# A change to a kernel

A Trainium2 kernel in raw Bass. Each change is traced through the code before it is run; then its result is given, and at the end why.

## The inputs

From the reference program:

~~~python
D_MODEL = 1024
BATCH = 1
SEQ = 256
DEPTH = 1
CHUNK = 64
D_CONV = D_MODEL
CONV_WIDTH = 31
SSM_EXPAND = 2
D_INNER = SSM_EXPAND * D_MODEL
HEAD_DIM = 64
N_SSM_HEADS = D_INNER // HEAD_DIM
D_STATE = 128
N_GROUPS = 4
SSM_CONV_WIDTH = 4
D_XBC = D_INNER + 2 * N_GROUPS * D_STATE
D_FF = ((8 * D_MODEL // 3 + 255) // 256) * 256
IN_COLS = 2 * D_CONV + D_INNER + D_XBC + N_SSM_HEADS + 2 * D_MODEL
NORM_EPS = 1e-6
LN_EPS = 1e-5
DEPTH_2 = 2
N_MIXERS = 2
A_HEADS = 8
A_DK = 128
A_DV = 128
A_CONV = 5
A_W = A_HEADS * A_DK
A_VW = A_HEADS * A_DV
A_CONV_CH = 2 * A_W + A_VW
A_IN = 2 * A_W + 2 * A_VW + 4 * A_HEADS
B_HEADS = 4
B_DK = 128
B_DV = 256
B_RANK = 16
B_TAU = 16.0
B_KW = B_HEADS * B_DK
B_VW = B_HEADS * B_DV
B_IN = 2 * B_KW + 2 * B_VW + 2 * B_RANK
D_FF_2 = 4 * D_MODEL
DEEPNORM_ALPHA = (2 * DEPTH_2) ** 0.25
DEEPNORM_BETA = (8 * DEPTH_2) ** -0.25
RMS_EPS = 1e-6
N_A_LAYERS = (DEPTH_2 + 1) // 2
N_B_LAYERS = DEPTH_2 // 2
F32 = jnp.float32
def setup_inputs(seed=0):
    out = dict(first_inputs(seed))
    for name, value in second_inputs(seed + 1).items():
        if name != "x":
            out[name + "_2"] = value
    return out
def setup_inputs(seed=0):
    import zlib
    import numpy as np
    out = dict(_drawn_inputs(seed))
    spreads = {}
    factors = {'b_ada_mix': 5.066,
     'conv_dw_b': 8.0,
     'conv_ln_w': 3.951,
     'conv_ln_b': 8.0,
     'ssm_conv_b': 8.0,
     'd_skip': 8.0,
     'ssm_norm_w': 2.867,
     'b_ada_ffn': 4.08,
     'a_norm_g_2': 8.0,
     'b_gate_b_2': 5.967,
     'b_norm_g_2': 8.0}
    for name, (base, spread) in spreads.items():
        noise = np.random.default_rng([zlib.crc32(name.encode()), seed]).standard_normal(out[name].shape)
        drawn = base * np.exp(spread * noise) if base else spread * noise
        out[name] = __import__('jax').numpy.asarray(drawn.astype(out[name].dtype))
    for name, factor in factors.items():
        out[name] = (out[name] * factor).astype(out[name].dtype)
    return out
~~~

## The kernel

This version passes the check below. Parts that the changes do not touch are left out, as marked.

~~~python
import math
from contextlib import ExitStack
import concourse.bass as bass
from concourse import mybir
F32 = mybir.dt.float32
F32R = mybir.dt.float32r
I32 = mybir.dt.int32
ALU = mybir.AluOpType
ACT = mybir.ActivationFunctionType
P = 128
T = 256
NT = T // P
D = 1024
DT = D // P
KT = 8
COLS = 256
D_INNER = 2048
NH = 32
NG = 4
# ... lines 20 to 23 left out
CW = 31
# ... lines 25 to 33 left out
class Chain:
    def __init__(self, eng, sem):
        self.eng, self.sem, self.n, self.off = eng, sem, 0, 0
    def link(self, ins):
        self.tick(ins)
        self.wait()
# ... lines 40 to 42 left out
    def wait(self, back=0):
        self.eng.wait_ge(self.sem, self.n - back + self.off)
    def loop(self, j, per, times):
        self.start, self.per, self.times = self.n, per, times
        self.off = j * per
    def done(self):
        assert self.n - self.start == self.per, (self.n - self.start, self.per)
        self.n, self.off = self.start + self.per * self.times, 0
class Section:
    def __init__(self, name, src, nb, kts=(KT,), lo="vector"):
        self.name, self.src, self.nb, self.kts = name, src, nb, list(kts)
# ... lines 54 to 56 left out
def program(nc, a, out):
# ... lines 58 to 63 left out
    w_in = a["w_in"][0]
    a_in = a["a_w_in_2"][0]
    b_in = a["b_w_in_2"][0]
    OFF_Z, OFF_XBC = 2 * D, 2 * D + D_INNER
    OFF_DT = OFF_XBC + D_INNER + 2 * NG * P
    OFF_G = OFF_DT + NH
    A_QKV, A_Z = 3 * D, 3 * D
    A_BA = A_Z + D
    B_QK, B_V, B_R = D, D, 2 * D
    B_GL = 3 * D
    SECS = [
        Section("conv_b", cols(w_in, D), 4),
        Section("conv_a", cols(w_in, 0), 4),
        Section("xbc", cols(w_in, OFF_XBC), 12, lo="gpsimd"),
        Section("z", cols(w_in, OFF_Z), 8, lo="gpsimd"),
        Section("g", cols(w_in, OFF_G), 8, lo="gpsimd"),
        Section("conv_out", cols(a["w_conv_out"][0], 0), 4),
        Section("ssm_out", a["w_ssm_out"][0], 8, (8, 8)),
        Section("w_out", cols(a["w_out"][0], 0), 4, lo="gpsimd"),
        Section("ffn_in", pairs(a["w_ffn_in"][0], 0, D_FF), 22),
        Section("ffn_down", a["w_ffn_down"][0], 16, FF_CHUNKS),
        Section("a_qkv", cols(a_in, 0), 12, lo="gpsimd"),
        Section("a_z", cols(a_in, A_Z), 4, lo="gpsimd"),
# ... lines 87 to 89 left out
        Section("b_qk", cols(b_in, 0), 4),
        Section("b_v", cols(b_in, B_V), 4),
        Section("b_r", cols(b_in, B_R), 4),
# ... lines 93 to 96 left out
    SEC = {s.name: s for s in SECS}
    for k in ("conv_b", "conv_a", "xbc", "z", "g", "conv_out", "ssm_out", "w_out", "ffn_in", "a_qkv"):
        SEC[k].flat = True
    ADA_PLAN = {"conv_b": (1, 1, 1, 1), "conv_a": (1, 1, 1, 1), "ssm_out": (0, 1, 1, 1, 1, 0, 0, 0),
                "ffn_in": (0, 1, 0, 1, 0, 1, 0, 1) + (0,) * 14}
    ADA_FIRST = [("w_ada_mix", b) for b in range(8)]
    ADA_REST = [("w_ada_ffn", b) for b in range(8)] + [("w_ada_mix", b) for b in range(8, 12)] + \
        [("w_ada_ffn", b) for b in range(8, 12)]
    order = [("ada", n) for n in range(len(ADA_FIRST))]
    w = t = o = 0
    before = None
    for s in SECS:
        s.pos, s.ada = [], []
        s.g0, s.w0, s.t0, s.o0 = len(order), w, t, o
        s.ahead = before is not None and before.lo == s.lo
        if before:
            before.next = s
        for b in range(s.nb):
# ... lines 115 to 117 left out
            for _ in range(ADA_PLAN.get(s.name, (0,) * s.nb)[b]):
                s.ada[b].append(sum(k == "ada" for k, _ in order))
                order.append(("ada", s.ada[b][-1]))
        w, t, o = w + s.nb, t + 2 * s.nb, o + 2 * s.nb // s.chunks
        before = s
# ... lines 123 to 130 stand in the diff
        assert b_.flat or not any(a_.ada[-4:])
    def place(s, b, u):
        return s.pos[b] if s.flat else s.g0 + u
    def kt_of(s, u):
        return s.kts[u % s.chunks]
    def over_blocks(eng, s, body, chain=None, per=0):
        if s.flat:
            for b in range(s.nb):
                body(b, b % 4, b == s.nb - 1, b // 4)
            return
        turns = (s.nb - 1) // 4
        if turns:
            with eng.Fori(0, turns) as j:
                if chain:
                    chain.loop(j, per, turns)
                for u in range(4):
                    body(4 * j + u, u, False, j)
                if chain:
                    chain.done()
        for b in range(4 * turns, s.nb):
            body(b, b % 4, b == s.nb - 1, turns)
    with ExitStack() as ctx:
# ... lines 153 to 158 left out
        def sem(name):
            return ctx.enter_context(nc.semaphore(name))
# ... lines 161 to 167 left out
        maskf = at("maskf", 96, [P, 3 * P])
# ... lines 169 to 171 left out
        ident = at("ident", 101, [P, P])
        ones = maskf[:, P:2 * P]
        par = at("par", 102, [P, 768])
# ... lines 175 to 182 left out
        dtb = small("dtb", 2 * NH)
        gab = small("gab", 64)
        dtt = small("dtt", 2 * NH)
        dat = small("dat", 2 * NH)
        spt = [small(f"spt{i}", 64) for i in range(4)]
        dsk = small("dsk", 32 + 16)
        AR = 108
        def ar(name, tile, shape, dt=F32):
            return at(name, AR + tile, shape, dt)
        UP = ar("UP", 0, [P, DT, T + CW - 1])
# ... lines 193 to 201 left out
        DATH = ar("DATH", 21, [P, 2 * NH], F32R)
        DATL = ar("DATL", 21.25, [P, 2 * NH], F32R)
        NEG = ar("NEG", 94, [P, P])
        ADA2A = ar("ADA2A", 78, [P, 2 * D])
        ES = ar("ES", 84, [P, 4, 3 * P])
        CT = ar("CT", 38, [P, DT, T])
        ADAG = ar("ADAG", 54, [P, D])
# ... lines 209 to 214 stand in the diff
        NR = ar("NR", 96, [P, 2, T])
        HIDH = ar("HIDH", 0, [P, 32, T], F32R)
        HIDL = ar("HIDL", 32, [P, 32, T], F32R)
# ... lines 218 to 220 left out
        pm = psum("pm", [P, 4, 512])
        landed = [sem(f"landed{i}") for i in range(4)]
        raw_used = sem("raw_used")
        ada_used = sem("ada_used")
        hi_ready = sem("hi_ready")
# ... lines 226 to 235 stand in the diff
                                                   ("xc", "mean", "sq", "sum", "std", "t", "hh", "hl"))
        ln_ok, full_ok, conv_ok, o_ok = sem("ln_ok"), sem("full_ok"), sem("conv_ok"), sem("o_ok")
        evac_a = sem("evac_a")
# ... lines 239 to 241 left out
        rows, prow = [], {}
        def param(name, ap, n):
            prow[name] = sum(r[1] for r in rows)
# ... lines 245 to 251 stand in the diff
        param("conv_ln_w", vec(a["conv_ln_w"][0]), 8)
        param("conv_ln_b", vec(a["conv_ln_b"][0]), 8)
        param("conv_dw_b", vec(a["conv_dw_b"][0]), 8)
        param("ssm_conv_b", vec(a["ssm_conv_b"][0]), 24)
        param("ssm_norm_w", vec(a["ssm_norm_w"][0]), 16)
        param("norm_ffn_w", vec(a["norm_ffn_w"][0]), 8)
        param("final_norm_w", vec(a["final_norm_w"]), 8)
        param("ssm_conv_w", a["ssm_conv_w"][0].rearrange("w (t p) -> (w t) p", p=P), SW * 24)
        param("conv_dw_w", a["conv_dw_w"][0].rearrange("w (t p) -> (w t) p", p=P), CW * DT)
        param("a_conv", a["a_conv_2"][0].rearrange("w (t p) -> (w t) p", p=P), AW * 24)
        param("a_norm_g", a["a_norm_g_2"], 1)
        param("b_norm_g", vec(a["b_norm_g_2"][0]), 2)
        param("gate_b", a["b_gate_b_2"][0].rearrange("d (t p) -> (d t) p", p=P), 8)
        for k in ("ln1_g", "ln1_b", "ln2_g", "ln2_b"):
            param(k, a[k + "_2"].rearrange("l (t p) -> (l t) p", p=P), 16)
        NPAR = sum(n for _, n in rows)
        NPT = -(-NPAR // P)
        assert NPT <= 6
        def pc(name, i, n=1):
            return par[:, ds(i + prow[name], n)]
        pieces, r0 = [], 0
        for ap, n in rows:
            done = 0
            while done < n:
                m = min(n - done, P - (r0 + done) % P)
                pieces.append((ap[done:done + m, :], (r0 + done) % P, (r0 + done) // P, m))
                done += m
            r0 += n
        def bcast(v, n):
            return bass.AP(tensor=v.tensor, offset=v.offset, ap=[[0, P], [1, n]])
        def ada_src(name, b):
            w = a[name][0].rearrange("(k p) c -> p k c", p=P)
            if b < 8:
                return w[:, b, 0:2 * D]
# ... lines 286 to 292 stand in the diff
                elif gb >= 4:
                    kind, n = order[gb - 4]
                    if kind == "w":
                        sp.wait_ge(raw_used, 2 * (n + 1))
                    else:
                        sp.wait_ge(ada_used, n + 1)
            def load_ada(n):
                name, b = (ADA_FIRST + ADA_REST)[n]
                gb = ADA_AT[n]
                slot_free(gb, None)
                dst = raw[:, gb % 4].rearrange("p k c -> p (k c)")
# ... lines 304 to 311 stand in the diff
                k = kt_of(s, u)
                if s.name == "ffn_in":
                    src = s.src(2 * j + u // 2, u % 2)
                elif s.chunks == 1:
                    src = s.src(b)
                else:
                    pair = 2 * j + u // 2 if s.chunks == 2 else j
                    k0 = sum(s.kts[:u % s.chunks])
                    src = s.src.rearrange("(k p) c -> p k c", p=P)[:, k0:k0 + k, ds(pair * COLS, COLS)]
# ... lines 321 to 328 stand in the diff
            eng.wait_ge(landed[gb % 4], 16 * (gb // 4 + 1) + (0 if s.flat else 4 * (b - u)))
        def split_hi(act, s, b, u, h):
            k = kt_of(s, u)
            if h == 0:
                landed_wait(act, s, b, u)
            tt = 2 * b + s.t0 + h
            act.wait_ge(w_used, tt + 1)
            act.activation(whi[:, (s.t0 + 2 * u + h) % 4, 0:k], raw[:, place(s, b, u) % 4, 0:k, h * P:h * P + P],
                           ACT.Copy).then_inc(hi_ready, 1)
        def split_lo(v, s, b, u, h):
            k = kt_of(s, u)
            slot = (s.t0 + 2 * u + h) % 4
            if h == 0:
                landed_wait(v, s, b, u)
            v.wait_ge(w_used, 2 * b + s.t0 + h + 1)
            v.wait_ge(hi_ready, 2 * b + s.t0 + h + 1)
            v.tensor_tensor(wlo[:, slot, 0:k], raw[:, place(s, b, u) % 4, 0:k, h * P:h * P + P],
                            whi[:, slot, 0:k].bitcast(F32), ALU.subtract).then_inc(raw_used, 1)
        def split_section(eng, split, s, evac, chain=None, per=0, extra=None):
            ahead = s.hi_ahead if split is split_hi else s.lo_done
            next_ahead = s.next and s.next.name != "ffn_in" and (split is split_hi or s.next.ahead)
            if split and not ahead:
                if split is split_lo:
# ... lines 352 to 354 left out
            def body(b, u, last, j):
                for h in range(2):
                    if split and not last:
# ... lines 358 to 365 left out
            over_blocks(eng, s, body, chain, per)
# ... lines 367 to 376 left out
        def pe_first(pe, s, rhs, ready, b, u, j):
            hi_part, lo_part = ready
            for h in range(2):
                pe.wait_ge(hi_ready, 2 * b + s.t0 + h + 1)
                pe.wait_ge(raw_used, 2 * (b + s.w0) + h + 1)
                if s.name == "ffn_in":
                    pe.wait_ge(evac_a, 2 * (2 * j + u // 2) + EV["ffn_in"] + h - 1)
# ... lines 384 to 399 left out
        def pe_section(pe, s, rhs, tok_major=False, free=None, ready=None, after=None):
            pe.wait_ge(acc_free, s.o0 + 4)
            block_ = pe_block(pe, s, rhs, tok_major, free, ready)
            def body(b, u, last, j):
                block_(b, u, last, j)
                if after:
                    after(b)
            over_blocks(pe, s, body)
        def pe_block(pe, s, rhs, tok_major=False, free=None, ready=None):
            def body(b, u, last, j, only=(0, 1)):
# ... lines 410 to 463 left out
        norm_list = [("mix", 0, X), ("conv", 1, ACC), ("ffn", 0, X), ("final", 0, X), ("ln1_0", 1, X), ("ln2_0", 1, X),
                     ("ln1_1", 1, X), ("ln2_1", 1, X)]
        NORM = {}
        for n, (name, mean, src) in enumerate(norm_list):
            NORM[name] = (n, mean, sum(m for _, m, _ in norm_list[:n]), src)
        HN = {"mix": 0, "ffn": 1, "final": 2, "gdn": 3, "ln1_0": 4, "ln2_0": 5, "gla": 6, "ln1_1": 7, "ln2_1": 8}
        FULL = {"mix": 0, "final": 1, "ln1_0": 2, "ln2_0": 3, "ln1_1": 4}
        BEFORE = {"ffn": "w_out", "final": "ffn_down", "ln1_0": "a_out", "ln2_0": "mlp2_0", "ln1_1": "b_out",
                  "ln2_1": "mlp2_1"}
        def src_ready(eng, name, k):
            if name == "mix":
# ... lines 475 to 479 left out
        def norm_pe(pe, name):
            n, mean, nm, src = NORM[name]
            if mean:
                for k in range(DT):
                    src_ready(pe, name, k)
                    m = pe.matmul(pm[:, 0, 0:T], ones, src[:, k], start=k == 0, stop=k == DT - 1)
                m.then_inc(n_mean, 1)
            sq = SQ[name]
            for k in range(DT):
                pe.wait_ge(n_sq, 8 * n + k + 1)
                m = pe.matmul(pm[:, 1, 0:T], ones, sq[:, k], start=k == 0, stop=k == DT - 1)
            m.then_inc(n_sum, 1)
        def norm_act(act, name, shift, dst=None, between=None):
            n, mean, nm, src = NORM[name]
            sq = SQ[name]
            act.preload_act_table_set("natural_log_exp_and_others")
            for k in range(DT):
                if mean:
                    act.wait_ge(n_xc, 8 * nm + k + 1)
                else:
                    src_ready(act, name, k)
                act.activation(sq[:, k], src[:, k], ACT.Square).then_inc(n_sq, 1)
            act.wait_ge(n_sum, n + 1)
            inv_sqrt(act, NR[:, 1], pm[:, 1, 0:T], D, 1 if mean else 0, n_std)
            if between:
                between()
            for k in range(DT):
                act.wait_ge(n_t, 8 * n + k + 1)
                if name == "conv":
                    act.activation(H[:, k], sq[:, k], ACT.Silu, bias=shift(k)).then_inc(u_s, 1)
                    act.wait_ge(u_s, k + 1)
                    act.activation(UH[:, k], H[:, k], ACT.Copy).then_inc(u_hi, 1)
                else:
                    d_ = (HH if dst is None else dst)[:, k]
                    if shift is None:
                        act.activation(d_, sq[:, k], ACT.Copy).then_inc(n_hh, 1)
                    else:
                        act.activation(d_, sq[:, k], ACT.Identity, bias=shift(k)).then_inc(n_hh, 1)
# ... lines 518 to 523 left out
        def norm_dve(v, name, scale, shift, between=None):
            n, mean, nm, src = NORM[name]
            sq = SQ[name]
            if mean:
                v.wait_ge(n_mean, nm + 1)
                for k in range(DT):
                    v.scalar_tensor_tensor(src[:, k], pm[:, 0, 0:T], -1.0 / D, src[:, k], ALU.mult, ALU.add)\
                     .then_inc(n_xc, 1)
            v.wait_ge(n_std, n + 1)
            for k in range(DT):
                v.scalar_tensor_tensor(sq[:, k], src[:, k], scale(k), NR[:, 1], ALU.mult, ALU.mult).then_inc(n_t, 1)
            if name == "ln2_1":
                return
            if between:
                between()
            for k in range(DT):
                if name == "conv":
                    v.wait_ge(u_hi, k + 1)
                    v.tensor_tensor(UL[:, k], H[:, k], UH[:, k].bitcast(F32), ALU.subtract).then_inc(u_lo, 1)
                    continue
                v.wait_ge(n_hh, 8 * HN[name] + k + 1)
                if shift is None:
                    v.tensor_tensor(HL[:, k], sq[:, k], HH[:, k].bitcast(F32), ALU.subtract).then_inc(n_hl, 1)
                else:
                    v.scalar_tensor_tensor(HL[:, k], sq[:, k], shift(k), HH[:, k].bitcast(F32), ALU.add, ALU.subtract)\
                     .then_inc(n_hl, 1)
# ... lines 550 to 555 left out
        def mod_col(i):
            return lambda k: MOD[:, i + k:i + k + 1]
        def par_col(name, i=0):
            return lambda k: pc(name, i + k)
        SQX = ar("SQX", 72, [P, DT, T])
        SQ = {name: SQX for name in NORM}
        SQ["mix"], SQ["conv"] = ACC, CT
# ... lines 563 to 598 left out
        gw = ar("gw", 49, [NH, 2, 512])
        glt = ar("glt", 53, [NH, T])
        BH = ar("BH", 54, [P, 2, T])
        QKH = ar("QKH", 56, [P, 2, T])
        VH = ar("VH", 58, [P, NT, T])
        DD = ar("DD", 60, [P, 2, 2, T])
# ... lines 605 to 614 stand in the diff
        u_s, u_hi, u_lo = sem("u_s"), sem("u_hi"), sem("u_lo")
        xbc_ok = sem("xbc_ok")
        xs_t, xs_ok, cb_p, cb_ok = sem("xs_t"), sem("xs_ok"), sem("cb_p"), sem("cb_ok")
        seg_p, e_ok, m_ok, y_p, y_ok = (sem(k) for k in ("seg_p", "e_ok", "m_ok", "y_p", "y_ok"))
# ... lines 619 to 644 left out
        cs = small("cs", 8)
        cum = small("cum", 2 * NH)
# ... lines 647 to 649 left out
        EV = {"xbc": 0, "ffn_in": 24, "a_qkv": 46, "mlp1_0": 70, "mlp1_1": 102}
# ... lines 651 to 664 left out
        def ffn_in_pe(pe):
            s = SEC["ffn_in"]
            def free(b, u, h, j):
                m = 2 * j + u // 2
                if u % 2 == 0:
                    pe.wait_ge(evac_a, 2 * m + EV["ffn_in"] + h - 1)
                else:
                    pe.wait_ge(acc_free, 4 * m + s.o0 + 2 * h + 2)
            def rest_sums3(b):
                if b == 10:
                    pe.wait_ge(rest_part, 3)
                    pe.wait_ge(mod1_ok, 1)
                    for i in range(8):
                        m = pe.matmul(pm[:, 3, i:i + 1], ADAG[:, i * P:i * P + P], ones[:, 0:1], start=True, stop=True)
                    m.then_inc(rest_sum, 1)
            pe_section(pe, s, hrhs, free=free, after=rest_sums3, ready=(lambda k: pe.wait_ge(n_hh, 8 * HN["ffn"] + k + 1),
                                                                lambda k: pe.wait_ge(n_hl, 8 * HN["ffn"] + k + 1)))
        @block.gpsimd
        def _(pool):
            c = Chain(pool, gchain)
            c.link(pool.memset(ident[:], 0.0))
            c.link(pool.affine_select(out=ident[:].bitcast(F32R), in_=ident[:], compare_op=ALU.not_equal, fill=1.0, base=0,
# ... lines 687 to 691 left out
            for m in (maskf, maskb, slo, suo):
                c.link(pool.memset(m[:], 1.0))
            tri(maskf[:, 0:P], -1, 1, 0)
            tri(maskf[:, 2 * P:], -1, 1, 0)
# ... lines 696 to 699 left out
            c.link(pool.memset(NEG[:], -1e30))
            tri(NEG[:], 1, -1, -1)
            pool.nop().then_inc(masks, 1)
# ... lines 703 to 708 stand in the diff
            lo_section(SEC["g"])
            pool.wait_ge(ylo, 16)
            for lv in range(7):
# ... lines 712 to 742 left out
            pool.wait_ge(n_hl, 8 * HN["ln2_0"] + 8)
# ... lines 744 to 763 left out
                    pool.tensor_tensor(half(qd, 1), half(f, 1), edge(f, 0, b - 1), ALU.subtract).then_inc(dd_ok, 1)
                c.done()
            norm_pool(pool, "ln1_1", par_col("ln1_b", 8), X)
# ... lines 767 to 788 stand in the diff
            def conv_b(b, u, h, j):
                tile_done(act, SEC["conv_b"], b, h)
                act.activation(G[:, ds(2 * b + h, 1)], acc[:, out_slot(SEC["conv_b"], u, h), 0:T], ACT.Sigmoid)\
                   .then_inc(acc_free, 1)
            split_section(act, split_hi, SEC["conv_b"], conv_b)
            def a_more(b):
                if b == 0:
                    act.preload_act_table_set("natural_log_exp_and_others")
                    act.wait_ge(dt_in, 16 * 8)
                    act.activation(dtb[:, NH:], dtb[:, NH:], ACT.Exp).then_inc(ez, 1)
                    act.activation(gab[:, 16:32], gab[:, 16:32], ACT.Exp).then_inc(ez, 1)
# ... lines 800 to 802 left out
            split_section(act, split_hi, SEC["conv_a"], None, extra=a_more)
            def conv_first(s, dst, w, bias):
                def evac(b, u, h, j):
                    tile_done(act, s, b, h)
                    act.activation(dst[:, ds(2 * b + h, 1)], acc[:, out_slot(s, u, h), 0:T], ACT.Identity,
                                   scale=pc(w[0], 2 * b + h + w[1]), bias=pc(bias, 2 * b + h) if bias else 0.0)\
# ... lines 809 to 814 left out
            split_section(act, split_hi, SEC["xbc"], conv_first(SEC["xbc"], XBC, ("ssm_conv_w", 3 * 24), "ssm_conv_b"),
# ... lines 816 to 822 left out
            def xbc_silu(quad):
                act.wait_ge(acc_free, SEC["xbc"].o0 + 4 + 4 * quad + 4)
                act.activation(XBC[:, 4 * quad:4 * quad + 4], XBC[:, 4 * quad:4 * quad + 4], ACT.Silu).then_inc(xbc_ok, 1)
# ... lines 826 to 849 left out
            split_section(act, split_hi, SEC["z"], table_evac(SEC["z"], Z, ACT.Silu), extra=z_more)
            def decay(q):
                for u in range(2):
# ... lines 853 to 855 left out
                    act.activation(pm[:, u, T:3 * P], pm[:, u, T:3 * P], ACT.Exp, bias=cum[:, NH + h:NH + h + 1])\
# ... lines 857 to 864 left out
            act.preload_act_table_set("natural_log_exp_and_others")
# ... lines 866 to 868 left out
            for q in range(16):
                b = q // 2 + 1
                split_hi(act, SEC["g"] if b < 8 else SEC["conv_out"], b % 8, b % 4, q % 2)
# ... lines 872 to 887 left out
                if q == 14:
                    for k in range(DT):
                        act.wait_ge(n_t, 8 * NORM["conv"][0] + k + 1)
                        act.activation(CT[:, k], CT[:, k], ACT.Silu, bias=pc("conv_ln_b", k)).then_inc(u_s, 1)
# ... lines 892 to 896 left out
            def conv_more(b):
                if b == 0:
                    y_square(3)
                    act.activation(G[:, 0:8], G[:, 0:8], ACT.Sigmoid).then_inc(cg_ok, 1)
                    act.preload_act_table_set("natural_log_exp_and_others")
# ... lines 902 to 904 left out
                elif b == 2:
                    act.wait_ge(w_used, SEC["conv_out"].t0 + 4)
                    for k in range(16):
                        if k % 4 == 0:
                            act.wait_ge(yn, k // 4 + 1)
                        act.activation(YH[:, k], XBC[:, k], ACT.Copy, scale=pc("ssm_norm_w", k)).then_inc(yhi, 1)
                    act.activation(G[:, 8:16], G[:, 8:16], ACT.Sigmoid).then_inc(sgate_ok, 1)
            split_section(act, split_hi, SEC["conv_out"], None, extra=conv_more)
# ... lines 913 to 917 left out
            split_section(act, split_hi, SEC["ssm_out"], None, extra=merged_hi)
# ... lines 919 to 921 left out
            split_section(act, split_hi, SEC["w_out"], None)
            def ffn_hi():
                for h in range(2):
                    split_hi(act, SEC["ffn_in"], 0, 0, h)
                act.wait_ge(mod_ok, 1)
            norm_act(act, "ffn", mod_col(24), between=ffn_hi)
            def ffn_gate(b, u, h, j):
                if u % 2 == 0:
                    tile_done(act, SEC["ffn_in"], b, h)
                    q = (u // 2) * 2 + h
                    act.wait_ge(acc_free, 2 * b + SEC["ffn_in"].o0 + 2 * h - 2)
                    act.activation(TMP[:, q], acc[:, out_slot(SEC["ffn_in"], u, h), 0:T], ACT.Silu)\
# ... lines 934 to 937 left out
            def qkv_first(b, u, h, j):
                s = SEC["a_qkv"]
                tile_done(act, s, b, h)
                act.activation(QKV[:, 2 * b + h], acc[:, out_slot(s, u, h), 0:T], ACT.Copy,
                               scale=pc("a_conv", 2 * b + h + 2 * 24)).then_inc(evac_a, 1)
            def qkv_silu(b):
                act.wait_ge(acc_free, SEC["a_qkv"].o0 + 4 + 2 * b + 2)
                act.activation(QKV[:, 2 * b:2 * b + 2], QKV[:, 2 * b:2 * b + 2], ACT.Silu).then_inc(qkv_ok, 2)
# ... lines 946 to 966 left out
            def z_more(b):
# ... lines 968 to 978 left out
                elif b < 3:
                    r = KSQ if b == 2 else SQX
                    act.wait_ge(qk_sum, b)
                    act.preload_act_table_set("natural_log_exp_and_others")
# ... lines 983 to 986 left out
            split_section(act, split_hi, SEC["a_z"], table_evac(SEC["a_z"], ZA, ACT.Silu), extra=z_more)
# ... lines 988 to 991 left out
            id8 = bass.AP(tensor=ident[:].tensor, offset=ident[:].offset, ap=[ident[:].ap[0], [0, 8], [1, P]])
# ... lines 993 to 997 left out
            def head_scale(l, u):
                r = HR[:, 2 * l:2 * l + 2]
                act.wait_ge(hn_p, l + 1)
                if u == 0:
                    act.preload_act_table_set("natural_log_exp_and_others")
# ... lines 1003 to 1014 left out
            for g in range(2):
# ... lines 1016 to 1036 left out
                for u in range(2):
                    act.wait_ge(vna_ok, 2 * g + u + 1)
                    for hh, h in enumerate(heads(2 * g + u)):
# ... lines 1040 to 1051 left out
            for h in range(2):
                split_hi(act, SEC["a_out"], 0, 0, h)
            for u in range(2):
                head_hi(2 + u)
            split_section(act, split_hi, SEC["a_out"], None)
            norm_act(act, "ln1_0", par_col("ln1_b"))
            def mlp(k):
# ... lines 1059 to 1066 left out
                split_section(act, split_hi, s, relu)
                split_section(act, split_hi, SEC[f"mlp2_{k}"], None)
                norm_act(act, f"ln2_{k}", par_col("ln2_b", 8 * k), X if k else None)
            mlp(0)
            def l2_act(i, size):
                act.preload_act_table_set("natural_log_exp_and_others")
# ... lines 1073 to 1085 left out
            split_section(act, split_hi, SEC["b_qk"], b_qk)
            split_section(act, split_hi, SEC["b_v"], b_v)
            split_section(act, split_hi, SEC["b_r"], table_evac(SEC["b_r"], RG, ACT.Silu))
            act.wait_ge(gl_p, 1)
            act.activation(glt[:], pm[0:NH, 2, 0:T], ACT.Copy).then_inc(gl_ok, 1)
# ... lines 1091 to 1109 left out
            split_section(act, split_hi, SEC["b_out"], None)
            norm_act(act, "ln1_1", par_col("ln1_b", 8))
# ... lines 1112 to 1116 left out
                act.wait_ge(ot_ok, 2 * tk + 2)
                act.dma_start(out[0].rearrange("(t p) d -> p t d", p=P)[:, tk], XOUT[:, tk]).then_inc(out_sem, 16)
        @block.vector
        def _(v):
# ... lines 1121 to 1131 stand in the diff
                    ins = v.tensor_scalar(dst, src, cs[:, k:k + 1], None, ALU.mult)
                else:
                    ins = v.scalar_tensor_tensor(dst, src, cs[:, k:k + 1], dst, ALU.mult, ALU.add)
                if free:
                    ins.then_inc(ada_used, 1)
                else:
                    c.link(ins)
            for n, (name, b) in enumerate(ADA_FIRST):
                v.wait_ge(landed[n % 4], 16 * (n // 4 + 1))
# ... lines 1141 to 1158 stand in the diff
                gb = ADA_AT[n8]
                v.wait_ge(landed[gb % 4], 16 * (gb // 4 + 1))
                v.wait_ge(ada_used, n8)
                r = raw[:, gb % 4].rearrange("p k c -> p (k c)")
# ... lines 1163 to 1168 left out
            def b_more(b):
                for n in SEC["conv_b"].ada[b]:
                    ada_rest(n - 8)
            split_section(v, split_lo, SEC["conv_b"], None, extra=b_more)
            def conv_a(b, u, h, j):
                tile_done(v, SEC["conv_a"], b, h)
                v.tensor_tensor(UP[:, ds(2 * b + h, 1), CW - 1:], acc[:, out_slot(SEC["conv_a"], u, h), 0:T],
# ... lines 1176 to 1192 left out
            def steps():
                v.wait_ge(dt_p, 1)
                v.wait_ge(dt_in, 16 * 8)
                for tk in range(NT):
                    c.link(v.tensor_tensor(spt[0][:, tk * NH:tk * NH + NH], pm[:, 2, tk * NH:tk * NH + NH],
                                           dtb[:, 0:NH], ALU.add))
                c.link(v.scalar_tensor_tensor(spt[1][:], spt[0][:], -1.0, spt[0][:], ALU.mult, ALU.max))
                v.nop().then_inc(sp_x, 1)
            def log_decays():
                v.wait_ge(ez, 1)
                for tk in range(NT):
                    c.link(v.scalar_tensor_tensor(dat[:, tk * NH:tk * NH + NH], dtt[:, tk * NH:tk * NH + NH], -1.0,
                                                  dtb[:, NH:], ALU.mult, ALU.mult))
# ... lines 1206 to 1208 left out
                c.link(v.tensor_copy(dsk[0:64, NH:], dsk[0:64, 0:NH:2]))
                c.link(v.tensor_copy(dsk[64:P, NH:], dsk[64:P, 1:NH:2]))
                v.nop().then_inc(dat_ok, 1)
            def a_more(b):
                if b == 0:
                    steps()
                elif b == 2:
                    softplus(0, spt[0][:, 0:2 * NH], dtt[:])
# ... lines 1217 to 1221 left out
            split_section(v, split_lo, SEC["conv_a"], conv_a, extra=a_more)
            v.wait_ge(ada_used, 8 + 8)
            v.nop().then_inc(rest_part, 1)
            TAPS = [(i, w_) for tiles in ((0, 1, 2, 3), (4, 5), (6, 7)) for w_ in range(CW) for i in tiles]
            tapped, sums, late = {}, {}, []
            def taps(n):
                for _ in range(min(n, len(TAPS))):
                    i, w_ = TAPS.pop(0)
                    src, at_ = UP[:, i, w_:w_ + T], slice(i % 2 * T, i % 2 * T + T)
                    sum_ = acc[:, 2, at_] if late else pm[:, i // 2 % 2, at_]
                    wt = pc("conv_dw_w", i + w_ * DT)
                    if w_ == 0:
# ... lines 1234 to 1236 left out
                        c.tick(v.tensor_scalar(sum_, src, wt, pc("conv_dw_b", i), ALU.mult, ALU.add))
                    else:
                        c.wait(c.n - tapped[i])
                        c.tick(v.scalar_tensor_tensor(ACC[:, i] if w_ == CW - 1 else sum_, src, wt, sums.get(i, sum_),
                                                      ALU.mult, ALU.add))
                    tapped[i], sums[i] = c.n, sum_
            def conv_rest(s, dst, w, shifts):
                def evac(b, u, h, j):
# ... lines 1245 to 1247 left out
                    for n, (tap, sh) in enumerate(shifts):
# ... lines 1249 to 1251 left out
                        ins = v.scalar_tensor_tensor(d_, x_, pc(w, i + 24 * tap), d_, ALU.mult, ALU.add)
# ... lines 1253 to 1260 left out
            def xbc_more(b):
                taps(2)
                if b == 3:
                    v.wait_ge(cum_p, 1)
                    v.wait_ge(lnd_ok, 1)
                    v.tensor_tensor(cum[:], dtt[:], pm[:, 2, 0:2 * NH], ALU.subtract).then_inc(bias_ok, 1)
                    v.wait_ge(rest_sum, 1)
                    c.link(v.tensor_tensor(MOD[:, 24:40], pm[:, 3, 0:16], pc("b_ada_ffn", 0, 16), ALU.add))
                    c.link(v.scalar_tensor_tensor(MOD[:, 32:40], MOD[:, 32:40], 1.0, pc("norm_ffn_w", 0, 8), ALU.add,
# ... lines 1270 to 1286 left out
            def y_out(q):
                v.wait_ge(y_p, 2 * q + 2)
                yt, half = XBC[:, q], y_bank(q)
                v.scalar_tensor_tensor(half, yt, dsk[:, NH + q:NH + q + 1], half, ALU.mult, ALU.add).then_inc(y_ok, 1)
# ... lines 1291 to 1293 left out
            for q in range(16):
# ... lines 1295 to 1312 left out
                elif q == 15:
                    v.wait_ge(raw_used, 2 * SEC["conv_out"].w0)
# ... lines 1315 to 1321 left out
            def conv_out(b, u, h, j):
                tile_done(v, SEC["conv_out"], b, h)
# ... lines 1324 to 1326 left out
                v.tensor_tensor(H[:, i], acc[:, out_slot(SEC["conv_out"], u, h), 0:T], G[:, i], ALU.mult)\
# ... lines 1328 to 1387 left out
            def ffn_lo():
                v.wait_ge(raw_used, 2 * SEC["ffn_in"].w0)
# ... lines 1390 to 1392 left out
            def ffn_up(b, u, h, j):
                s = SEC["ffn_in"]
                if u % 2 == 1:
# ... lines 1396 to 1398 left out
                    v.wait_ge(evac_a, EV["ffn_in"] + 4 * j + 2 * (u // 2) + h + 1)
# ... lines 1400 to 1434 left out
            def decay_sides(h):
# ... lines 1436 to 1440 left out
                v.tensor_scalar(GM[:, 2 * h + 1], maskf[:, 0:P], gcol(gd, 0, 1, h), None, ALU.mult).then_inc(gm_l, 1)
# ... lines 1442 to 1498 left out
            def head_lo(l):
                v.wait_ge(n_hh, 8 * HN["gdn"] + 2 * l + 2)
                v.tensor_tensor(HL[:, 2 * l:2 * l + 2], H[:, 2 * l:2 * l + 2], HH[:, 2 * l:2 * l + 2].bitcast(F32),
                                ALU.subtract).then_inc(n_hl, 2)
            for u in range(2):
                beta_side(u, u)
            for g in range(2):
# ... lines 1506 to 1540 left out
                for u in range(2):
                    l = 2 * g + u
                    v.wait_ge(s1_p, l + 1)
                    for hh, h in enumerate(heads(l)):
# ... lines 1545 to 1552 left out
                for u in range(2):
                    l = 2 * g + u
                    v.wait_ge(r_p, l + 1)
                    for hh, h in enumerate(heads(l)):
# ... lines 1557 to 1561 left out
                for u in range(2):
                    l = 2 * g + u
                    v.wait_ge(s2_p, l + 1)
                    for hh, h in enumerate(heads(l)):
# ... lines 1566 to 1572 left out
            for h in range(2):
                split_lo(v, SEC["a_out"], 0, 0, h)
# ... lines 1575 to 1581 left out
            split_section(v, split_lo, SEC["a_out"], residual(SEC["a_out"], None))
            norm_dve(v, "ln1_0", par_col("ln1_g"), par_col("ln1_b"))
            def mlp(k):
# ... lines 1585 to 1594 left out
                split_section(v, split_lo, s, lo, c, 8)
                s2 = SEC[f"mlp2_{k}"]
                v.wait_ge(full_ok, 8 * FULL[f"ln1_{k}"] + 8)
                split_section(v, split_lo, s2, residual(s2, None))
                norm_dve(v, f"ln2_{k}", par_col("ln2_g", 8 * k), par_col("ln2_b", 8 * k))
            mlp(0)
            for name in ("b_qk", "b_v", "b_r"):
                split_section(v, split_lo, SEC[name], None)
            c.link(v.memset(onet[:], 1.0))
            v.wait_ge(lg_p, 1)
            for d in range(2):
                for k in range(4):
                    i = 4 * d + k
                    c.tick(v.tensor_scalar(LA[:, i], acc[:, i // 2, (i % 2) * T:(i % 2) * T + T], pc("gate_b", i), None, ALU.add))
# ... lines 1609 to 1622 left out
            with v.Fori(0, B_HEADS) as h:
# ... lines 1624 to 1627 left out
                id2 = bass.AP(tensor=ident[:].tensor, offset=ident[:].offset, ap=[ident[:].ap[0], [0, 2], [1, P]])
# ... lines 1629 to 1657 left out
            for k in range(8):
                c.tick(v.scalar_tensor_tensor(H[:, k], H[:, k], pc("b_norm_g", k % 2), RG[:, k], ALU.mult, ALU.mult))
# ... lines 1660 to 1662 left out
            split_section(v, split_lo, SEC["b_out"], residual(SEC["b_out"], None))
            norm_dve(v, "ln1_1", par_col("ln1_g", 8), par_col("ln1_b", 8))
            mlp(1)
        @block.tensor
        def _(pe):
# ... lines 1668 to 1673 stand in the diff
                    d_, tk = 2 * q + i // 2, i % 2
                    m = pe.transpose(acc[:, q, i * P:i * P + P], XIN[:, tk, d_ * P:d_ * P + P], ident[:])
                m.then_inc(xt_p, 1)
            pe.wait_ge(par_in, 16 * len(pieces))
            for bk in range(2):
                for i in range(4 * bk, min(4 * bk + 4, NPT)):
                    n = min(P, NPAR - P * i)
                    m = pe.transpose(pm[:, bk, (i % 4) * P:(i % 4) * P + n], PRW[0:n, i, :], ident[0:n, 0:n])
                m.then_inc(par_t, 1)
            def ada_sums(n, src, done, i0=0):
# ... lines 1684 to 1690 stand in the diff
                return (lambda k: pe.wait_ge(n_hh, 8 * HN[name] + k + 1),
                        lambda k: pe.wait_ge(n_hl, 8 * HN[name] + k + 1))
            pe_section(pe, SEC["conv_b"], hrhs, ready=h_parts("mix"))
            def small_tok(w_, src, done):
                pe.wait_ge(dt_in, 16 * 8)
                for tk in range(NT):
                    for k in range(DT):
                        m = pe.matmul(pm[:, 2, tk * NH:tk * NH + NH], src[:, k, tk * P:tk * P + P], w_[:, k],
                                      start=k == 0, stop=k == DT - 1)
                m.then_inc(done, 1)
            pe.wait_ge(full_ok, 8 * FULL["mix"] + 8)
            small_tok(ws1, H, dt_p)
            pe_section(pe, SEC["conv_a"], hrhs)
            def xbc_more(b):
                if b == 2:
                    pe.wait_ge(dat_ok, 1)
                    pe.matmul(pm[:, 2, 0:2 * NH], maskf[:, 0:P], dat[:], start=True, stop=True).then_inc(cum_p, 1)
# ... lines 1708 to 1710 left out
            def xs_turn(g_, tk):
                pe.wait_ge(xbc_ok, 3 + g_)
                pe.wait_ge(xs_ok, 2 * g_ + tk)
                for i in range(4):
                    m = pe.transpose(pm[:, 3, i * P:i * P + P], XBC[:, 4 * g_ + i, tk * P:tk * P + P], ident[:])
# ... lines 1716 to 1734 left out
            twice = maskf[:, 0:P].bitcast(F32R)
# ... lines 1736 to 1738 left out
            def decays(q):
# ... lines 1740 to 1743 left out
                for u in range(2):
# ... lines 1745 to 1749 left out
                    for n, dat_ in enumerate((DATH, DATL)):
                        d0, d1 = every(dat_[:, h:h + 1]), every(dat_[:, NH + h:NH + h + 1])
                        pe.matmul(pm[:, u, 0:2 * P], d0, maskf[:, 0:2 * P].bitcast(F32R), start=n == 0, stop=False, **kw)
                        pe.matmul(tail, d1, twice, start=False, stop=False, **kw)
                    pe.matmul(diag, ident[:].bitcast(F32R), never, start=False, stop=True, **kw).then_inc(seg_p, 1)
# ... lines 1755 to 1771 left out
            for q in range(16):
# ... lines 1773 to 1777 left out
                elif q == 10:
                    pe.wait_ge(xs_ok, 8)
                    pe.wait_ge(conv_ok, 1)
                    for k in range(DT):
                        m = pe.matmul(pm[:, 3, 0:T], ones, ACC[:, k], start=k == 0, stop=k == DT - 1)
                    m.then_inc(n_mean, 1)
                elif q == 12:
                    pe.wait_ge(n_sq, 8 * NORM["conv"][0] + 8)
                    for k in range(DT):
                        m = pe.matmul(pm[:, 3, 0:T], ones, CT[:, k], start=k == 0, stop=k == DT - 1)
# ... lines 1788 to 1791 left out
            def y_sums(b):
                if b == 0:
                    pe.wait_ge(ysq, 4)
                    for gi in range(NG):
                        for k in range(4):
                            m = pe.matmul(pm[:, gi // 2, (gi % 2) * T:(gi % 2) * T + T], ones, Z[:, 4 * gi + k],
                                          start=k == 0, stop=k == 3)
                    m.then_inc(ysum, 1)
            pe_section(pe, SEC["conv_out"], urhs, ready=(lambda k: pe.wait_ge(u_hi, k + 1),
# ... lines 1801 to 1817 left out
            def gates(b):
                if b == 0:
                    pe.wait_ge(n_t, 8 * NORM["final"][0] + 8)
                    small_tok(ws2, SQX, ba_p)
# ... lines 1822 to 1825 left out
            for q in range(4):
                for i in range(4):
                    s_ = 4 * q + i
                    o_ = pm[:, q, i * P:i * P + P]
                    pe.matmul(o_, LF[:, s_], maskf[:, 0:P], start=True, stop=False)
                    m = pe.matmul(o_, LB[:, s_], maskb[:, P:2 * P], start=False, stop=True)
                m.then_inc(eg_p, 1)
            def rows(b):
                if b == 0:
                    pe.wait_ge(ee_a, 1)
                    for i, (side, tk, d) in enumerate(((slo[:, 0:P], 0, 0), (suo[:, 0:P], 1, 1), (maskf[:, 0:P], 1, 0),
# ... lines 1837 to 1841 left out
                    for q in range(4):
                        pe.wait_ge(ee_a, q + 1)
                        pe.matmul(pm[:, q], ones, GM[:, 4 * q:4 * q + 4], start=True, stop=True).then_inc(br_p, 1)
# ... lines 1845 to 2057 left out
~~~

## The check

Each version is built for the chip and then run in the instruction-level simulator with its race detector on. The run must end, and the outputs must be finite and agree with the reference within bounds. A version can fail by a data race, a semaphore race, a deadlock, NaN or inf, wrong values, a read of memory that it has not written, or a refusal by the build. The simulator fills memory that was never written with NaN and refuses most reads of bytes that still belong to an earlier tile.

## Change 1, to the kernel above

~~~diff
--- before.py
+++ after.py
@@ -123,8 +123,8 @@
     before.next = None
     SEC["a_out"].ahead, SEC["a_z"].next = True, None
     for s in SECS:
-        s.hi_ahead = s.name != "conv_b"
-        s.lo_done = s.ahead or s.name in ("conv_out", "ffn_in")
+        s.hi_ahead = True
+        s.lo_done = s.ahead or s.name in ("conv_b", "conv_out", "ffn_in")
     ADA_AT = [i for i, (k, _) in enumerate(order) if k == "ada"]
     assert len(ADA_AT) == len(ADA_FIRST) + len(ADA_REST)
     for a_, b_ in zip(SECS, SECS[1:]):
@@ -209,6 +209,7 @@
         XT = at("XT", 72, [P, 2, NT, 512])
         YH = at("YH", 80, [P, 16, T], F32R)
         PRW = ar("PRW", 78, [P, 6, P])
+        CIN = ar("CIN", 81, [DT, P])
         XIN = ar("XIN", 22, [P, NT, D])
         ADA = ar("ADA", 30, [P, 2 * D])
         MOD = ar("MOD", 95, [P, 48])
@@ -226,10 +227,13 @@
         w_used = sem("w_used")
         acc_free = sem("acc_free")
         vchain, achain, gchain = sem("vchain"), sem("achain"), sem("gchain")
-        par_in, x_in = sem("par_in"), sem("x_in")
+        par_in, x_in, dt_in = sem("par_in"), sem("x_in"), sem("dt_in")
+        ws1 = ar("ws1", 91, [P, DT, NH])
+        ws2 = ar("ws2", 92, [P, DT, NH])
+        ws3 = ar("ws3", 93, [P, DT, NH])
         masks = sem("masks")
         par_t, par_ok = sem("par_t"), sem("par_ok")
-        silu_c = sem("silu_c")
+        silu_c, c_in, c_p = sem("silu_c"), sem("c_in"), sem("c_p")
         ada_part, ada_sum, mod_ok = sem("ada_part"), sem("ada_sum"), sem("mod_ok")
         xt_p, x_ok = sem("xt_p"), sem("x_ok")
         n_xc, n_mean, n_sq, n_sum, n_std, n_t, n_hh, n_hl = (sem(f"norm_{k}") for k in
@@ -245,7 +249,6 @@
             rows.append((ap, n))
         def vec(v):
             return v.rearrange("(t p) -> t p", p=P)
-        param("c", vec(a["c"][0]), 8)
         param("b_ada_mix", vec(a["b_ada_mix"][0]), 24)
         param("b_ada_ffn", vec(a["b_ada_ffn"][0]), 24)
         param("norm_mix_w", vec(a["norm_mix_w"][0]), 8)
@@ -286,7 +289,6 @@
             return w[:, 2 * (b - 8):2 * (b - 8) + 2, 2 * D:3 * D]
         @block.sync
         def _(sp):
-            sp.dma_start(XIN[:], a["x"][0].rearrange("(t p) d -> p t d", p=P)).then_inc(x_in, 16)
             def slot_free(gb, w):
                 if not isinstance(gb, int):
                     sp.wait_ge(raw_used, 2 * (w - 3))
@@ -304,8 +306,18 @@
                 if b >= 8:
                     dst = dst.rearrange("p (k c) -> p k c", k=2)
                 sp.dma_start(dst, ada_src(name, b)).then_inc(landed[gb % 4], 16)
-            for n in range(len(ADA_FIRST)):
+            for n in range(4):
                 load_ada(n)
+            sp.dma_start(XIN[:], a["x"][0].rearrange("(t p) d -> p t d", p=P)).then_inc(x_in, 16)
+            sp.dma_start(dtb[:, 0:NH], bcast(a["dt_bias"][0], NH)).then_inc(dt_in, 16)
+            sp.dma_start(dtb[:, NH:], bcast(a["a_log"][0], NH)).then_inc(dt_in, 16)
+            sp.dma_start(dsk[:, 0:NH], bcast(a["d_skip"][0], NH)).then_inc(dt_in, 16)
+            load_ada(4)
+            sp.dma_start(gab[:, 0:16], bcast(a["a_dt_bias_2"][0].rearrange("d h -> (d h)"), 16)).then_inc(dt_in, 16)
+            sp.dma_start(gab[:, 16:32], bcast(a["a_alog_2"][0].rearrange("d h -> (d h)"), 16)).then_inc(dt_in, 16)
+            load_ada(5)
+            load_ada(6)
+            load_ada(7)
             def load(s, b, u, j):
                 slot = place(s, b, u) % 4
                 slot_free(s.pos[b] if s.flat else b + s.g0, b + s.w0)
@@ -321,8 +333,13 @@
                 sp.dma_start(raw[:, slot, 0:k, :], src).then_inc(landed[slot], 16)
                 for n in s.ada[b] if s.flat else ():
                     load_ada(n)
+            def with_sides(s, b, u, j):
+                load(s, b, u, j)
+                if s.name == "conv_b" and b == 1:
+                    for w_, src, off in ((ws1, w_in, OFF_DT), (ws2, a_in, A_BA), (ws3, b_in, B_GL)):
+                        sp.dma_start(w_[:], src.rearrange("(k p) c -> p k c", p=P)[:, :, off:off + NH]).then_inc(dt_in, 16)
             for n, s in enumerate(SECS):
-                over_blocks(sp, s, lambda b, u, last, j, s=s: load(s, b, u, j))
+                over_blocks(sp, s, lambda b, u, last, j, s=s: with_sides(s, b, u, j))
             sp.wait_ge(out_sem, 16 * 2)
         def landed_wait(eng, s, b, u):
             gb = place(s, b, u)
@@ -605,10 +622,6 @@
         KQ = ar("KQ", 64, [P, 2, 2, T])
         SS = ar("SS", 68, [P, NT, T])
         XOUT = ar("XOUT", 0, [P, NT, D])
-        ws1 = ar("ws1", 91, [P, DT, NH])
-        ws2 = ar("ws2", 92, [P, DT, NH])
-        ws3 = ar("ws3", 93, [P, DT, NH])
-        dt_in = sem("dt_in")
         dt_p, sp_x, sp_e = sem("dt_p"), sem("sp_x"), sem("sp_e")
         ez = sem("ez")
         rest_part, rest_sum = sem("rest_part"), sem("rest_sum")
@@ -703,6 +716,7 @@
             def lo_section(s):
                 split_section(pool, split_lo, s, None)
             pool.wait_ge(mod0_ok, 1)
+            pool.wait_ge(n_hl, 8)
             norm_pool(pool, "mix", mod_col(0), H)
             lo_section(SEC["xbc"])
             lo_section(SEC["z"])
@@ -767,22 +781,22 @@
         @block.scalar
         def _(act):
             c = Chain(act, achain)
-            for ap, p0, i, m in pieces:
+            act.dma_start(CIN[:], vec(a["c"][0])).then_inc(c_in, 16)
+            act.preload_act_table_set("silu_and_others")
+            for n, (ap, p0, i, m) in enumerate(pieces):
+                if n == 4:
+                    act.wait_ge(c_p, 1)
+                    act.activation(cs[:], pm[:, 2, 0:DT], ACT.Silu).then_inc(silu_c, 1)
+                    act.preload_act_table_set("natural_log_exp_and_others")
                 act.dma_start(PRW[p0:p0 + m, i, :], ap).then_inc(par_in, 16)
-            act.dma_start(dtb[:, 0:NH], bcast(a["dt_bias"][0], NH)).then_inc(dt_in, 16)
-            act.dma_start(dtb[:, NH:], bcast(a["a_log"][0], NH)).then_inc(dt_in, 16)
-            act.dma_start(dsk[:, 0:NH], bcast(a["d_skip"][0], NH)).then_inc(dt_in, 16)
-            act.dma_start(gab[:, 0:16], bcast(a["a_dt_bias_2"][0].rearrange("d h -> (d h)"), 16)).then_inc(dt_in, 16)
-            act.dma_start(gab[:, 16:32], bcast(a["a_alog_2"][0].rearrange("d h -> (d h)"), 16)).then_inc(dt_in, 16)
-            for w_, src, off in ((ws1, w_in, OFF_DT), (ws2, a_in, A_BA), (ws3, b_in, B_GL)):
-                act.dma_start(w_[:], src.rearrange("(k p) c -> p k c", p=P)[:, :, off:off + NH]).then_inc(dt_in, 16)
             for q in range(4):
                 act.wait_ge(xt_p, q + 1)
                 act.activation(X[:, 2 * q:2 * q + 2], acc[:, q].rearrange("p (d t) -> p d t", d=2), ACT.Copy)\
                    .then_inc(x_ok, 1)
-            act.wait_ge(par_ok, 2)
-            act.activation(cs[:], pc("c", 0, 8), ACT.Silu).then_inc(silu_c, 1)
-            norm_act(act, "mix", mod_col(0))
+            def conv_b_hi():
+                for h in range(2):
+                    split_hi(act, SEC["conv_b"], 0, 0, h)
+                norm_act(act, "mix", mod_col(0), between=conv_b_hi)
             def o_hi(i):
                 act.wait_ge(o_ok, i + 1)
                 act.activation(HH[:], H[:], ACT.Copy).then_inc(n_hh, 8)
@@ -1121,11 +1135,7 @@
             c = Chain(v, vchain)
             c.link(v.memset(sc[:, 0:1], RMS_EPS))
             c.link(v.memset(sc[:, 1:2], LN_EPS))
-            for bk in range(2):
-                v.wait_ge(par_t, bk + 1)
-                n = min(512, NPAR - 512 * bk)
-                v.tensor_copy(par[:, 512 * bk:512 * bk + n], pm[:, bk, 0:n]).then_inc(par_ok, 1)
-            v.wait_ge(par_ok, 2)
+            c.link(v.memset(UP[:, :, 0:CW - 1], 0.0))
             v.wait_ge(silu_c, 1)
             def ada_step(dst, src, k, first, free):
                 if first:
@@ -1141,18 +1151,24 @@
                 if n:
                     v.wait_ge(ada_used, n)
                 ada_step(ADA[:], raw[:, n % 4].rearrange("p k c -> p (k c)"), b, b == 0, True)
+                if n == 3:
+                    for bk in range(2):
+                        v.wait_ge(par_t, bk + 1)
+                        m = min(512, NPAR - 512 * bk)
+                        v.tensor_copy(par[:, 512 * bk:512 * bk + m], pm[:, bk, 0:m]).then_inc(par_ok, 1)
+                    v.wait_ge(par_ok, 2)
             v.wait_ge(ada_used, len(ADA_FIRST))
             v.nop().then_inc(ada_part, 1)
+            split_lo(v, SEC["conv_b"], 0, 0, 0)
             v.wait_ge(ada_sum, 1)
             c.link(v.tensor_tensor(MOD[:, 0:16], pm[:, 3, 0:16], pc("b_ada_mix", 0, 16), ALU.add))
             c.link(v.scalar_tensor_tensor(MOD[:, 8:16], MOD[:, 8:16], 1.0, pc("norm_mix_w", 0, 8), ALU.add, ALU.mult))
             v.nop().then_inc(mod0_ok, 1)
-            norm_dve(v, "mix", mod_col(8), mod_col(0))
+            norm_dve(v, "mix", mod_col(8), mod_col(0), lambda: split_lo(v, SEC["conv_b"], 0, 0, 1))
             def o_lo(i, name):
                 v.nop().then_inc(o_ok, 1)
                 v.wait_ge(n_hh, 8 * HN[name] + 8)
                 v.tensor_tensor(HL[:], H[:], HH[:].bitcast(F32), ALU.subtract).then_inc(n_hl, 8)
-            c.link(v.memset(UP[:, :, 0:CW - 1], 0.0))
             def ada_rest(n):
                 name, b = ADA_REST[n]
                 n8 = n + len(ADA_FIRST)
@@ -1668,6 +1684,8 @@
             pe.sem_inc(w_used, 4)
             pe.sem_inc(acc_free, 4)
             pe.wait_ge(masks, 2)
+            pe.wait_ge(c_in, 16)
+            pe.transpose(pm[:, 2, 0:DT], CIN[:], ident[0:DT, 0:DT]).then_inc(c_p, 1)
             pe.wait_ge(x_in, 16)
             for q in range(4):
                 for i in range(4):
@@ -1684,7 +1702,11 @@
                 for i in range(n):
                     m = pe.matmul(pm[:, 3, i:i + 1], src[:, i0 + i * P:i0 + i * P + P], ones[:, 0:1], start=True, stop=True)
                 m.then_inc(done, 1)
+            pe.wait_ge(par_ok, 2)
             norm_pe(pe, "mix")
+            pe.wait_ge(silu_c, 1)
+            for _ in range(10):
+                pe.matmul(pm[:, 2, 0:T], ones, maskf[:, 0:T], start=True, stop=True)
             pe.wait_ge(ada_part, 1)
             ada_sums(16, ADA, ada_sum)
             def h_parts(name):
~~~

### Trace

1. The hunks in order.
   - Flags: `hi_ahead` becomes True for every section, and `lo_done` gains `conv_b`.
   - `CIN` [8, 128] is new at AR tile 81.
   - `dt_in`, `ws1`, `ws2` and `ws3` are declared earlier. Semaphores `c_in` and `c_p` are new.
   - Parameter row `"c"` is dropped.
   - Sync: the `XIN` load moves behind four ADA loads. The five small loads and three `ws` loads move onto this queue.
   - Pool: `wait_ge(n_hl, 8)` is added before `norm_pool`.
   - Scalar: it loads `CIN`, applies Silu from `pm` bank 2 into `cs` inside the `pieces` loop, and gains `def conv_b_hi()`. The old `norm_act(act, "mix", mod_col(0))` line is removed.
   - Vector: the UP memset moves forward, the `par` copies move to n == 3, and `split_lo` of conv_b tile 0 is placed by hand.
   - Tensor: it transposes `CIN` into bank 2, waits on `par_ok` and `silu_c`, and runs ten matmuls into bank 2.

2. Space for `CIN`. `PRW` is [P, 6, P], or 768 floats, which is 3072 bytes. AR tiles are T floats, 1024 bytes each, since `DATL` follows the 64-float `DATH` at 21 by 0.25. `PRW` therefore ends at 81, and `CIN` takes 81 to 81.5. `ADA2A` covers 78 to 86. Its printed writer is the `ada_rest` path, which comes after `ada_sum` and `par_ok` on the vector queue, so the transposes have finished reading. No overlap in time is visible.

3. Does the `c` path close? The scalar queue issues `act.dma_start(CIN[:], ...)`, and `c_in` reaches 16. The tensor queue waits `masks` at 2 and `c_in` at 16, then does `pe.transpose(pm[:, 2, 0:DT], CIN[:], ident[0:DT, 0:DT]).then_inc(c_p, 1)`. Its input is 8 partitions by 128 and its output 128 by 8, which fits the identity. At piece 4 the scalar queue waits `c_p` at 1 and writes `cs` with `silu_c` incremented. The pool masks need nothing from the scalar queue in the printed lines. The path closes.

4. Can the ten warm-up matmuls collide with the Silu read of bank 2? The Trainium skill's PSUM page calls two engines on one bank and quadrant a collision. `pe.wait_ge(silu_c, 1)` stands directly before them, and `silu_c` is attached to the reading activation. Ordered.

5. Banks 0 and 1 hold parameter transposes. The vector queue copies them after n == 3, each copy incrementing `par_ok`. The added `pe.wait_ge(par_ok, 2)` precedes `norm_pe`, whose mix part writes bank 1. The copies wait for `par_t`. Those transposes wait `par_in` at `16 * len(pieces)`, and every piece is still issued by the scalar queue. No cycle arises here, because the scalar queue's only wait before `silu_c` and the remaining pieces is `c_p`, whose path closes by step 3 without `par_in` or `par_ok`.

6. `dt_in` now counts five small loads plus three `ws` loads, eight DMAs and 128 in all. The printed waits are `16 * 8`, the full count, so completion order among them does not matter. The `ws` loads sit behind conv_b block 1. conv_b starts at `order` position 8, with one ADA entry after each block, so block 0 is position 8 and block 1 is position 10. Their slots are freed by `ada_used` at 5 and 7. Those come from the vector ADA loop, which needs `silu_c` and, at n == 3, `par_t`. The `par_t` transposes also follow the `x_in` turn on the tensor queue. `XIN` is issued after only loads 0 to 3, which need no freeing. This closes.

7. Who runs the mix norm on the scalar engine? The removed line stood at the block's own level. The replacement reads:
   `def conv_b_hi():`
   `    for h in range(2):`
   `        split_hi(act, SEC["conv_b"], 0, 0, h)`
   `    norm_act(act, "mix", mod_col(0), between=conv_b_hi)`
   The `norm_act` line has the indentation of the `for`, so it belongs to the body of `conv_b_hi`. Is `conv_b_hi` called from outside? The next line is `def o_hi(i)`. The name is new with this diff, so no untouched line can call it. Its only mention as a value is inside itself. Python builds the function and emits nothing from it.

8. What waits on the missing instructions? In `norm_act`, the Square activations carry `.then_inc(n_sq, 1)`. Mix has n = 0, and in `norm_pe` the tensor queue waits `pe.wait_ge(n_sq, 8 * n + k + 1)`, which is `n_sq` at 1 for k = 0. The other uses of `n_sq` come from later norms. The scalar queue would have to pass its conv_b section to reach them.

9. Does the scalar queue get there? It goes on to `split_section(act, split_hi, SEC["conv_b"], conv_b)`. The evacuation of tile 0 begins with `tile_done(act, SEC["conv_b"], b, h)`, a wait for conv_b's product. The tensor queue issues that product after `norm_pe`, so it cannot arrive. The tensor queue stays at `n_sq >= 1`. The vector queue stays at or before `v.wait_ge(ada_sum, 1)`, since `ada_sums` also lies behind `norm_pe`. The pool stays at `mod0_ok`, then would wait `n_hl`. All four are held.

10. Is there an earlier symptom? `hi_ahead` is True, so the section prologue that would split block 0 is skipped. Block 0's high part is never written. The first split in the body appears to be for block 1: `2 * 1 + 0 = 2`, writing `whi` slots 2 and 3 and raising `hi_ready`. The body's exact call, lines 358 to 365, is left out.
    If it precedes the evacuation, `hi_ready` reaches 1 from the wrong tile. Vector's `split_lo(v, SEC["conv_b"], 0, 0, 0)` would then pass and read `whi` slot 0, which nothing has filled. That would be a NaN or unwritten read before the run goes quiet. The deciding lines are not printed, so this stays possible; the stall in steps 8 and 9 follows on every schedule.

11. The remaining places. The UP memset moves before the first conv_a write and keeps its chain link. The vector's two `split_lo` calls in the middle of the norm match `lo_done` for conv_b. The pool's added `n_hl` wait at 8 would be met by a running mix norm, but here `n_hl` needs `n_hh`, which the uncalled `norm_act` would have raised.

12. Weighing. The certain fault is the mis-nested `norm_act`: the mix norm and conv_b's first high split are never emitted. The tensor queue then waits for `n_sq` for ever and every other engine stops behind it. A read of the unfilled `whi` slot 0 may show first, depending on unseen lines. The forecast is a deadlock.

Verdict before the run: it deadlocks (chance of passing: 2 in 100).

### Result

The version read memory that it had not written, or went out of bounds.

~~~text
RuntimeError: Attempt to read data for sbuf tensor whi_50 (id: 7) accessed memory that's uninitialized
~~~

## Trying a fix

Step 7 names the fault: `norm_act` is nested inside the uncalled `conv_b_hi`. `whi_50` is the unwritten read that step 10 held possible. The call must stand at block level, so that the mix norm runs and its `between` fills `whi` slots 0 and 1.

~~~diff
--- before.py
+++ after.py
@@ -797,5 +797,5 @@
                 for h in range(2):
                     split_hi(act, SEC["conv_b"], 0, 0, h)
-                norm_act(act, "mix", mod_col(0), between=conv_b_hi)
+            norm_act(act, "mix", mod_col(0), between=conv_b_hi)
             def o_hi(i):
                 act.wait_ge(o_ok, i + 1)
~~~

The scalar queue now raises `n_sq`, runs the mix norm and makes both high halves of conv_b block 0 before `n_t` is awaited. `hi_ready` 1 and 2 then belong to the tiles that `split_lo` reads. The removed scalar wait on `par_ok` is covered through `n_sum`, which follows the tensor queue's own wait. The remaining risk is a second fault in left-out lines or in the reordered loads; a pass is likely. Chance of passing: 90 in 100.

The patched version passed the check.

The pass confirms that moving `norm_act` to block level cures the fault: the mix norm now runs, and its `between` fills both slots of block 0. The change's early split stays whole, and the move gives up none of it and adds no wait beyond the intended calls. No other printed definition shows this slip. The run does not single out the instruction that read `whi`, and the patched version was not run on a chip.

## Why change 1 failed

The deciding rule is the check's refusal of unwritten memory, together with the code's count: `hi_ready` says how many splits ran, not which slot they filled. Before the change, `hi_ahead` was False for conv_b, so the section's own prologue (`if split and not ahead`, its splits left out) covered block 0.

After the ADA loop, `split_lo(v, SEC["conv_b"], 0, 0, 0)` needs `hi_ready` at 1. The split under `if split and not last:`, whose lines are left out, is likely that of block 1, which needs `w_used` at 3 (preset to 4) and supplies that count from slot 2. The vector queue's read of slot 0 is then the likely one refused, because the tensor queue's readers stay behind `n_sq`.

By the code a chip would be harmed too: it would subtract whatever slot 0 held, and the tensor queue would then wait for `n_sq` for ever.

The trace in hindsight. Steps 7 and 8 found the causing line, and step 10 described the reported read, but called it only possible. Step 12 ranked the deadlock first as the certain fault.

Step 9 stopped short: it left the vector queue "at or before `v.wait_ge(ada_sum, 1)`" without running the instruction printed just above that wait, `split_lo(v, SEC["conv_b"], 0, 0, 0)`. Its waits are `w_used` 1, `hi_ready` 1 and block 0's landing, none of which needs `norm_pe`. The printed body opens with the guard, so the split very likely stands ahead of the evacuation (the guarded lines are left out), and a hang shows only once every queue has stopped, so the read comes first. Step 10's "the stall in steps 8 and 9 follows on every schedule" is therefore false, and so is step 12's forecast: the refused read ends the run before the stall. If no split came first, `hi_ready` would stay 0 and only the hang would remain.

Step 11 closed the two `split_lo` calls by matching `lo_done`, without asking who filled slots 0 and 1. It also put both "in the middle of the norm", but the first stands before `v.wait_ge(ada_sum, 1)`, ahead of `norm_dve`. Step 2 calls `ada_rest` the printed writer of `ADA2A`, but no printed line writes it, so that point rests on left-out lines.

To carry over. When a change drops a producer whose semaphore only counts, check whether a later producer's increment can satisfy the first consumer's wait. Run every queue up to its blocking wait before calling the result a hang.
